# A change to a kernel

A Trainium2 kernel in raw Bass. Each change is traced through the code before it is run; then its result is given, and at the end why.

## The inputs

From the reference program:

~~~python
D_MODEL = 1024
BATCH = 1
SEQ = 256
DEPTH = 2
HEAD_DIM = 64
CHUNK = 64
FOX_HEADS = 4
FOX_BLOCK = 128
GLA_HEADS = 4
GLA_LOWRANK = 16
GLA_TAU = 16.0
RET_HEADS = 4
ROPE_THETA = 10000.0
SSD_HEADS = 8
SSD_GROUPS = 2
SSD_STATE = 64
SSD_CONV = 4
SSD_INNER = SSD_HEADS * HEAD_DIM
SSD_CONV_CH = SSD_INNER + 2 * SSD_GROUPS * SSD_STATE
FOX_W = FOX_HEADS * HEAD_DIM
GLA_W = GLA_HEADS * HEAD_DIM
RET_W = RET_HEADS * HEAD_DIM
N_BRANCH = 4
FFN_HIDDEN = ((8 * D_MODEL + 3 * 256 - 1) // (3 * 256)) * 256
NORM_EPS = 1e-6
IN_SPLITS = (FOX_W, FOX_W, FOX_W, FOX_HEADS,
             GLA_W, GLA_W, GLA_W, GLA_LOWRANK, GLA_W,
             RET_W, RET_W, RET_W, RET_W,
             SSD_INNER, SSD_CONV_CH, SSD_HEADS,
             N_BRANCH * D_MODEL)
N_IN = sum(IN_SPLITS)
N_BRANCHES = 4
BRANCH_WIDTH = D_MODEL // N_BRANCHES
MOBA_HEADS = 4
MOBA_HEAD_DIM = BRANCH_WIDTH // MOBA_HEADS
MOBA_BLOCK = 256
MOBA_TOPK = 3
Q_BLOCK = 128
CONV_WIDTH = 3
DIFF_HEADS = 4
def setup_inputs(seed=0):
    out = dict(first_inputs(seed))
    for name, value in second_inputs(seed + 1).items():
        if name != "x":
            out[name + "_2"] = value
    return out
def setup_inputs(seed=0):
    import zlib
    import numpy as np
    out = dict(_drawn_inputs(seed))
    spreads = {}
    factors = {'fox_qn': 3.825,
     'fox_kn': 5.695,
     'gla_norm': 2.858,
     'ret_norm': 2.851,
     'ssd_conv_b': 3.059,
     'diff_lambda_2': 2.89,
     'ssd_norm': 2.985,
     'diff_subln_g_2': 3.668,
     'pool_scale_2': 2.999,
     'ffn_norm_g_2': 2.861}
    for name, (base, spread) in spreads.items():
        noise = np.random.default_rng([zlib.crc32(name.encode()), seed]).standard_normal(out[name].shape)
        drawn = base * np.exp(spread * noise) if base else spread * noise
        out[name] = jnp.asarray(drawn.astype(out[name].dtype))
    for name, factor in factors.items():
        out[name] = (out[name] * factor).astype(out[name].dtype)
    return out
~~~

## The kernel

This version passes the check below. Parts that the changes do not touch are left out, as marked.

~~~python
import math
from contextlib import ExitStack
import numpy as np
import concourse.bass as bass
from concourse import mybir
F32 = mybir.dt.float32
F32R = mybir.dt.float32r
I32 = mybir.dt.int32
U32 = mybir.dt.uint32
ALU = mybir.AluOpType
ACT = mybir.ActivationFunctionType
AX = mybir.AxisListType.X
P = 128
D = 1024
S = 256
KT = D // P
NT = S // P
# ... lines 18 to 22 left out
NE = 8
MORE = (2 * S) // (P + 1)
JOBS = NE + MORE + 1
FB = 256
# ... lines 27 to 55 left out
    at = 0
# ... lines 57 to 61 left out
    return np.eye(P, dtype=np.float32)
# ... lines 63 to 78 left out
def parameter_block(v):
# ... lines 80 to 88 left out
    half = lambda m: np.concatenate([twice(m), none(1)], 2)
# ... lines 90 to 99 left out
    at, out = 0, []
# ... lines 101 to 123 left out
def block_chunks(wa, wb, wd):
    J = wa.shape[1] // FB
    both = np.concatenate([wa.reshape(D, J, FB), wb.reshape(D, J, FB)], 2).reshape(D, J * 2 * FB)
# ... lines 127 to 177 left out
def program(nc, a, out, stop=99):
    ctx = ExitStack()
    with ctx:
# ... lines 181 to 186 left out
        def sb(name, shape, dtype=F32, at=None):
            size = int(np.prod(shape[1:])) * 4
            if at is None:
                at = top[0]
                top[0] += size + (-size) % 32
                assert top[0] <= base + room, (name, top[0] - base, room)
            return nc.alloc_sbuf_tensor_at(name, shape, dtype, offset=at)
        ring_at = top[0]
# ... lines 195 to 202 stand in the diff
        g_at = top[0]
        gates = sb("gates", [P, NT, 4096])
# ... lines 205 to 211 left out
        rstd_row = sb("rstd_row", [P, S], at=u_at + 9216)
# ... lines 213 to 220 stand in the diff
        rope_t = sb("rope_t", [P, 3, NT, 8, 32], at=g_at + 8192)
        sq = sb("sq", [P, NT, 512], at=g_at + 16384)
        fgain = sb("fgain", [P, D], at=g_at + 16384)
        NC = max(v[0] + v[1] for v in CST.values())
        cst = sb("cst", [P, NC])
        def C(name, lo_=0, n=None):
            at, w = CST[name]
            return cst[:, at + lo_:at + (w if n is None else lo_ + n)]
# ... lines 229 to 239 left out
        nstat = sb("nstat", [P, 8])
# ... lines 241 to 250 left out
        E = sb("E", [P, 6, 256])
# ... lines 252 to 311 left out
        jobpos, jobgate = jobtab[:, 0:NT], jobtab[:, NT:2 * NT]
# ... lines 313 to 328 left out
        hnorm = sb("hnorm", [P, NT, D], at=g_at + 20480)
# ... lines 330 to 333 left out
        bank = [ctx.enter_context(nc.psum_tensor(f"bank{i}", [P, 512], F32)) for i in range(8)]
        X = [4, 5, 6, 7]
# ... lines 336 to 339 left out
        def sem(name):
            return ctx.enter_context(nc.semaphore(name))
        full = [sem(f"bank_full{i}") for i in range(8)]
        free = [sem(f"bank_free{i}") for i in range(8)]
# ... lines 344 to 352 left out
        par2_loaded, rows_out, bias_in, fgain_in, stored = (sem(n) for n in
            ("par2_loaded", "bias_rows_out", "bias_in", "final_gain_in", "stored"))
        narrow_loaded, tiles_set = sem("narrow_loaded"), sem("constant_tiles_set")
        tri_ready = sem("triangles_ready")
        strips_zeroed = sem("strips_zeroed")
        angles_ready, rot_ready, rates_ready = sem("angles_ready"), sem("rotary_ready"), sem("rates_ready")
        lam_summed, lam_exp = sem("lambda_sums"), sem("lambda_exp")
        first_in = [sem(f"first_weights_in{i}") for i in range(3)]
        first_hi, first_lo = sem("first_weights_hi"), sem("first_weights_lo")
        norm_rstd, norm_h, norm_hi = sem("norm_rstd"), sem("norm_rows"), sem("norm_hi")
        silu_done, ghi_done = sem("silu_done"), sem("gated_hi")
        first_block_done, side_ready, gate_scaled, product_ready, glo_done = (sem(n) for n in
            ("first_channels_done", "remainder_products_out", "gate_scaled", "gated_product_ready", "gated_lo"))
        diag_ready = sem("rstd_diagonal_ready")
        route_m, route_e = sem("route_max"), sem("route_exp")
        chosen_ready, routed = sem("chosen_ready"), sem("routed")
        router_rounded, router_split = sem("router_rounded"), sem("router_split")
        rows_gained = sem("rows_gained")
        pick_ready = sem("pick_ready")
        gather_hi = sem("gather_hi")
        normal_out, slots_zeroed, places_ready, slots_filled = (sem(n) for n in
# ... lines 374 to 379 stand in the diff
        dve_link, act_link, pool_link = sem("vector_link"), sem("scalar_link"), sem("pool_link")
        STEPS = dict(z_abs=1, z_log=1, decay=1, fox_ss=1, fox_rstd=1, fox_qn=1, z_hi=1, z_lo=1, rows_hi=1, kq_hi=8, cb_lo=1, fox_exp=4, fox_p=4,
                     gla_prod=1, gla_p=4, gate_tanh=2, br_ss=3, br_rstd=3, y_gla=1, y_ret=1, rope=1, ret_decay=4,
                     conv_out=3, conv_tanh=3, xbc=3, ssd_x=1, ssd_e=8, ssd_p=8, ssd_dx=2, z_tanh=1, y_ssd=1,
                     y_hi=5, merged=8, whole=4, m_hi=4,
                     moba_exp=4, moba_p=4, conv_in=1, dif_exp=8, dif_p=4, kq2_hi=4, y_split=1, d_ss=1, d_rstd=1, y_dif=1, y_conv=1,
                     y_hi_b=4, merged_b=8, whole_b=4, m_hi_b=4)
        T = {name: sem(name) for name in STEPS}
        def at(name, l, n=1):
# ... lines 389 to 407 left out
        def claim(key, *banks, streamed=False):
            for b in banks:
                uses[b] += 1
                USE[key, b] = uses[b]
                if not streamed:
                    fulls[b] += 1
                    FULL[key, b] = fulls[b]
# ... lines 415 to 424 left out
        for k in phases:
# ... lines 426 to 460 left out
            else:
                J = FFJ[k[0]]
                FFB[k] = ffb
                if k[0] == "moe":
# ... lines 465 to 469 left out
                    for j in range(J):
                        claim((k, "U", j), j % 2, streamed=True)
                        if j == J - 1:
                            claim((k, "next"), 2, 3)
                        claim((k, "T", j), j % 2)
                    claim((k, "D"), X[0], X[1], streamed=True)
                    JU, JF = [m - n for m, n in zip(uses, u0)], [m - n for m, n in zip(fulls, f0)]
                    HALF[k, "last"] = len(HALF) + 1
# ... lines 478 to 484 stand in the diff
                        claim((k, "U", j), 0, 1, 2, 3, streamed=True)
                    claim((k, "R"), X[3])
                    claim((k, "D"), *X, streamed=True)
                    HALF[k, "D"] = len(HALF) + 1
                    c += 3 * J
                    ffb += 2 * J
                    last_x = [(b, USE[(k, "D"), b] + 1) for b in X]
        END = c
        READY = dict(zip(phases, XREADY))
# ... lines 494 to 498 left out
        def use(key, b):
            return USE[key, b]
        def ev(key, b):
            return USE[key, b] + 1
        def fl(key, b):
            return FULL[key, b]
        def ybank(k, i):
            return X[i % 4] if k[0] == "mix1" else X[2] if i in (0, 2) else X[3]
        def yrow(k, kt, part):
            if k[0] == "mix2" and kt > 1:
                return yrows[kt // 2 - 1][part][:, kt % 2, :]
# ... lines 510 to 515 stand in the diff
            u0(0, 0, 0)
            u1(0, 0, 1)
# ... lines 518 to 543 left out
        def job_walk(eng, J, first, last, u0, tr, u1, dn, behind, late, after=lambda j: None):
# ... lines 545 to 571 left out
        def each_job(eng, job):
            job(0, True, False)
            eng.wait_ge(routed, 1)
            nj = eng.value_load(jobs_i[0:1, MORE + 1:MORE + 2], min_val=NE, max_val=NE + MORE)
            end = eng.value_load(jobs_i[0:1, MORE + 2:MORE + 3], min_val=NE - 1, max_val=NE + MORE - 1)
            with eng.Fori(1, end) as e:
                job(e, False, False)
            job(end, False, True)
            return nj
        block = ctx.enter_context(nc.Block())
        @block.sync
        def _(sp):
# ... lines 584 to 595 left out
            for c in range(END - 2):
                if c == 2:
                    sp.dma_start(cst[:, :], a["cst"]).then_inc(cst_loaded, 16)
# ... lines 599 to 605 left out
            def job(e, expert, before):
# ... lines 607 to 610 left out
            sp.wait_ge(routed, 1)
            nj = sp.value_load(jobs_i[0:1, MORE + 1:MORE + 2], min_val=NE, max_val=NE + MORE)
            with sp.Fori(1, NE) as e:
                job(e, e, e - 1)
            with sp.If(nj > NE):
                with sp.Fori(NE, nj) as e:
                    before, expert = (sp.value_load(jobs_i[0:1, bass.ds(e - NE + i, 1)], min_val=0, max_val=NE - 1) for i in range(2))
                    job(e, expert, before)
# ... lines 619 to 627 stand in the diff
            ident = ident_t[:, :]
            def tr(dst, src):
# ... lines 630 to 687 left out
            def norm(k, tiles):
# ... lines 689 to 699 left out
            def rest_of_norm(k):
                key = ("norm", k[1], k[0])
                pe.wait_ge(free[X[1]], ev(key, X[1]))
                if READY[key] is not None:
                    norm(key, (2, 3))
# ... lines 705 to 958 left out
            def mixer(k):
# ... lines 960 to 1016 left out
                for pos in range(2 * nb):
                    n, half = divmod(pos, 2)
# ... lines 1019 to 1062 left out
            def feed_forward(k, J):
                c0 = CH[k]
                def up(j, it, c, half):
                    if j == 0:
                        for i in (2, 3) if half else (0,):
                            pe.wait_ge(free[X[i]], ev(("norm", k[1], k[0]), X[i]))
                    s, h = (c0 + c) % RAW, (c0 + c) % HI
# ... lines 1070 to 1097 stand in the diff
                        pe.wait_ge(free[b], use((k, "R"), b))
                        pe.wait_ge(diag_ready, DENSE[k] + 1)
                        for t in range(NT):
                            last = mm(bank[b][:, t * P:t * P + P], C("ones"), diag[:, t, :], start=True, stop=True)
                        last.then_inc(full[b], 1)
                def down(j, it, c):
                    if j == 0:
                        for b in X:
                            pe.wait_ge(free[b], use((k, "D"), b))
                    pe.wait_ge(glo_done, FFB[k] + 2 * j + 2 + 4 * it)
                    gh, gl = gated(j)
# ... lines 1109 to 1114 stand in the diff
                for i in range(2):
                    b = 2 + i
                    pe.wait_ge(free[b], use((k, "gather"), b))
                    for m in range(4):
                        for t in range(NT):
                            last = mm(bank[b][:, m * P:m * P + P], hrow[:, t, (4 * i + m) * P:(4 * i + m + 1) * P],
                                      pick[:, t, :], start=t == 0, stop=t == NT - 1)
                    last.then_inc(full[b], 1)
            def scatter(k, J, nj):
                last = nj - 1
                def turned():
                    b = X[2]
                    pe.wait_ge(pick_ready, 2)
                    pe.wait_ge(free[b], use((k, "turned"), b))
# ... lines 1129 to 1140 stand in the diff
                s, h = c % RAW, c % HI
                pe.wait_ge(lo_ready, c + 1 + 6 * it + 3 * J * e)
                def part(m, n):
                    dst, first, final = bank[X[n]][:, :], j == 0 and m == 0, j == J - 1 and m == 1
                    w = slice(m * 1024 + n * 512, m * 1024 + n * 512 + 512)
                    mm(dst, ghi[:, m, j % 2, :], hi[:, h, w], start=first, stop=False)
                    mm(dst, glo[:, m, j % 2, :], hi[:, h, w], start=False, stop=False)
                    return mm(dst, ghi[:, m, j % 2, :], lo[:, s, w], start=False, stop=final)
# ... lines 1149 to 1154 stand in the diff
                        between()
                last.then_inc(w_used, 1)
            def expert_job(k, J, e, first, last):
                c0, per = CH[k] - 1, 3 * J
                def up(j, it, c, half):
                    b = j % 2
                    if half == 0:
                        pe.wait_ge(free[b], use((k, "U", j), b) + 2 * it + JU[b] * e)
                    if j == 0:
                        pe.wait_ge(free[2 + half], ev((k, "gather"), 2 + half) + JU[2 + half] * e)
# ... lines 1165 to 1190 left out
                def down(j, it, c):
# ... lines 1192 to 1194 left out
                    down_rows(k, J, j, it, c, e, None if j == J - 1 else e,
                              between=(lambda: turn_block(J - 1, 0)) if last and j == J - 2 else lambda: None)
# ... lines 1197 to 1199 left out
            for k, ready in zip(phases, XREADY):
# ... lines 1201 to 1207 left out
                else:
                    b = X[0]
                    pe.wait_ge(router_split, 1)
                    for kt in range(KT):
                        if kt % 2 == 0:
                            pe.wait_ge(free[X[kt // 2]], ev(("norm", k[1], "moe"), X[kt // 2]))
                        o = bank[b][0:NE, 0:S]
                        mm(o, router_hi[:, kt, :], xhi[:, kt, :], start=kt == 0, stop=False)
# ... lines 1216 to 1226 stand in the diff
                    for o, m in ((8, "triu"), (16, "ones")):
# ... lines 1228 to 1233 stand in the diff
        @block.scalar
        def _(act):
            links = [0]
            def link(ins):
                links[0] += 1
                ins.then_inc(act_link, 1)
                act.wait_ge(act_link, links[0])
            def go(dst, src, f, **kw):
                return nc.scalar.activation(dst, src, f, **kw)
            def conv(c, it=0, eo=0, per=0):
                if c >= END and not per:
                    return
                act.wait_ge(raw_full[c % RAW], 16 * (c // RAW + 1) + 16 * it + 16 * (per // RAW) * eo)
                if c >= HI:
                    act.wait_ge(w_used, c - HI + 1 + 6 * it + per * eo)
                go(hi[:, c % HI, :], raw[:, c % RAW, :], ACT.Copy).then_inc(hi_ready, 1)
            def conv_first(i):
                act.wait_ge(first_in[i] if i < 3 else raw_full[0], 16)
                w = slice(512 * i, 512 * i + 512)
                go(hi[:, 0, w], raw[:, 0, w], ACT.Copy).then_inc(first_hi if i < 3 else hi_ready, 1)
# ... lines 1254 to 1260 left out
            def norm(k, n, ready):
                def squares():
# ... lines 1263 to 1266 left out
                    for t in range(NT):
                        last[:] = [go(hnorm[:, t, :] if k[2] == "moe" else hrow[:, t, :], x[:, t, :], ACT.Square,
                                  accum_out=nstat[:, t:t + 1])]
                last = []
                def scale():
# ... lines 1272 to 1288 left out
                between = n > 0 and k[2] != "moe"
# ... lines 1290 to 1316 left out
            def softmax_exp(key, b, h, dst, done):
                act.wait_ge(free[b], ev(key, b))
                go(dst[:, 0:P], dst[:, 0:P], ACT.Exp, scale=-1.0, bias=small[:, 16 + 2 * h:17 + 2 * h], accum_out=small[:, 32 + h:33 + h])
                go(dst[:, P:3 * P], dst[:, P:3 * P], ACT.Exp, scale=-1.0, bias=small[:, 17 + 2 * h:18 + 2 * h],
                   accum_out=small[:, 36 + h:37 + h]).then_inc(done, 1)
            def evac(key, b, dst, src, f=ACT.Copy, **kw):
                go(dst, src, f, **kw).then_inc(free[b], 1)
            def gemm_out(k, n):
# ... lines 1325 to 1327 left out
                for t in range(NT):
# ... lines 1329 to 1331 left out
                    else:
                        o = (n - mixb) * 512
                        evac((k, "gemm", n), b, gates[:, t, o:o + 512], bank[b][:, :], ACT.Tanh,
                             scale=nstat[:, 6 + t:7 + t])
# ... lines 1336 to 1490 left out
            def round_merged(k, half):
                for i in (2 * half, 2 * half + 1):
                    b = mbank(k, i)
                    wait_full((k, "mT", i), b)
                    go(mhi[:, 2 * i:2 * i + 2, :], bank[b][:, :].rearrange("p (j t) -> p j t", j=2), ACT.Copy,
                       scale=0.5).then_inc(T["m_hi" if k[0] == "mix1" else "m_hi_b"], 1)
            def mixer(k):
# ... lines 1498 to 1517 left out
                if first:
                    for i in range(1, ny):
                        round_y(k, i)
                    for j in range(4 * ny):
                        if j % 4 == 0:
                            conv(c + j // 4 + 2)
# ... lines 1524 to 1526 left out
                for i in range(4):
                    conv(c + i + 2)
                    if i == 1:
                        round_merged(k, 1)
# ... lines 1531 to 1537 stand in the diff
                        else:
                            act.wait_ge(w_used, c0 + c + 1 + 6 * it)
# ... lines 1540 to 1545 stand in the diff
                    if j == J - 1:
                        rounded(j, it)
                def rounded(j, it):
                    for m in range(2):
                        act.wait_ge(product_ready, FFB[k] + 2 * j + m + 1 + 4 * it)
                        go(gated(j)[0][:, m, :, :].rearrange("p t n -> p (t n)"), gprod[:, m, :], ACT.Copy).then_inc(ghi_done, 1)
# ... lines 1552 to 1555 left out
            def gathered(k, e):
                for i in range(2):
                    b = 2 + i
                    act.wait_ge(full[b], fl((k, "gather"), b) + JF[b] * e)
                    go(xhi[:, 4 * i:4 * i + 4, 0:P], bank[b][:, :].rearrange("p (m n) -> p m n", m=4), ACT.Copy).then_inc(gather_hi, 1)
            def rows_done(k, J, o, e, by_half=False, halves=(0, 1)):
                for n in halves:
                    if by_half and n == 0:
# ... lines 1564 to 1570 stand in the diff
                    if not (last and j == J - 2):
                        conv(c0 + c + 2, it, e, per)
                def up_done(j, it, c):
                    conv(c0 + c + 2, it, e, per)
# ... lines 1575 to 1578 left out
                def turn(j, it):
                    b = j % 2
                    act.wait_ge(full[b], fl((k, "T", j), b) + it + JF[b] * e)
                    go(ghi[:, :, j % 2, :], bank[b][:, 0:FB].rearrange("p (a b) -> p a b", a=2), ACT.Copy).then_inc(ghi_done, 1)
# ... lines 1583 to 1593 left out
            eps1, eps2 = epst[:, 0:1], epst[:, 1:2]
# ... lines 1595 to 1599 left out
            for k, ready in zip(phases, XREADY):
# ... lines 1601 to 1607 left out
                else:
                    def normalised(t):
                        act.wait_ge(rows_gained, t + 1)
                        go(hnorm[:, t, :], hrow[:, t, :], ACT.Copy, scale=nstat[:, 4 + t:5 + t]).then_inc(rows_normal, 1)
# ... lines 1612 to 1614 left out
                    normalised(1)
                    gathered(k, 0)
# ... lines 1617 to 1627 stand in the diff
        def _(dve):
            links = [0]
            V = nc.vector
            def link(ins):
                links[0] += 1
                ins.then_inc(dve_link, 1)
                dve.wait_ge(dve_link, links[0])
            def conv(c, it=0, eo=0, per=0):
                if c >= END and not per:
                    return
                dve.wait_ge(hi_ready, c + 1 + 6 * it + per * eo)
                V.tensor_tensor(lo[:, c % RAW, :], raw[:, c % RAW, :], hi[:, c % HI, :].bitcast(F32),
                                ALU.subtract).then_inc(lo_ready, 1)
            def conv_first(i):
# ... lines 1642 to 1646 left out
                V.tensor_tensor(lo[:, 0, w], raw[:, 0, w], hi[:, 0, w].bitcast(F32), ALU.subtract).then_inc(first_lo if i < 3 else lo_ready, 1)
            def lo_tiles(b, hi_sem, hi_val, i, gain, row=lambda kt, part: (xhi, xlo)[part][:, kt, :]):
# ... lines 1649 to 1656 left out
            def add_to_x(k, n):
# ... lines 1658 to 1665 left out
                for t in range(NT):
                    b, xx = banks[2 * n + t], x[:, t, n * 512:n * 512 + 512]
                    V.tensor_tensor(xx, bank[b][:, :], xx, ALU.add).then_inc(free[b], 1)
            def norm(k, n, before=None):
# ... lines 1670 to 1672 left out
                if f is None:
                    moe = phases[-1][0] == "moe"
                    if not moe:
                        dve.wait_ge(norm_rstd, n + 1)
                    dve.wait_ge(fgain_in, 16)
# ... lines 1678 to 1684 stand in the diff
                if f == "moe":
                    dve.wait_ge(router_rounded, 1)
                    V.tensor_tensor(router_lo[:, :, :], router[:, :, :], router_hi[:, :, :].bitcast(F32), ALU.subtract).then_inc(router_split, 1)
                col = (lambda kt: cols1[:, l, kt:kt + 1]) if f == "mix1" else (lambda kt: cols1[:, l, 8 + kt:9 + kt]) if f == "ffn1" \
                    else (lambda kt: cols2[:, l, kt:kt + 1]) if f == "mix2" else (lambda kt: cols2[:, l, 8 + kt:9 + kt])
                if f == "moe":
                    conv(CH[f, l] + 1)
# ... lines 1692 to 1695 left out
                if n > 0 and f == "mix1":
                    dve.wait_ge(narrow_rounded, l + 1)
                    V.tensor_tensor(wsm_lo[:, l], wsm[:, l], wsm_hi[:, :, :].bitcast(F32), ALU.subtract).then_inc(narrow_split, 1)
# ... lines 1699 to 1725 left out
            def maxima(key, b, h, dst, near, far):
                wait_full(key, b)
                V.tensor_tensor_reduce(out=dst[:, 0:P], in0=bank[b][:, 0:P], in1=near, scale=-1.0, scalar=BIG, op0=ALU.add, op1=ALU.min,
                                       accum_out=small[:, 16 + 2 * h:17 + 2 * h])
                V.tensor_tensor_reduce(out=dst[:, P:3 * P], in0=bank[b][:, P:3 * P], in1=far, scale=-1.0, scalar=BIG, op0=ALU.add, op1=ALU.min,
                                       accum_out=small[:, 17 + 2 * h:18 + 2 * h]).then_inc(free[b], 1)
# ... lines 1732 to 1773 left out
            def convolved(k, i):
                l = k[1]
                dve.wait_ge(T["conv_tanh"], at("conv_tanh", l, i + 1))
                xx = E[:, 2 * i:2 * i + 2, :]
# ... lines 1778 to 2106 left out
            def feed_forward(k, J):
# ... lines 2108 to 2111 left out
                def up_done(j, it, c):
# ... lines 2113 to 2118 left out
                    def scaled(m):
                        for i, dst in ((2 * m + 1, gprod), (2 * m, silu)):
# ... lines 2121 to 2132 stand in the diff
                        dve.wait_ge(free[b], ev((k, "R"), b))
                        scaled(0)
                    scaled(1)
                    if j == J - 1:
                        products(j, it)
                def products(j, it):
# ... lines 2139 to 2141 left out
                    for m in range(2):
                        dve.wait_ge(ghi_done, f0 + 2 * j + m + 1 + 4 * it)
                        gh, gl = (part[:, m, :, :].rearrange("p t n -> p (t n)") for part in gated(j))
                        V.tensor_tensor(gl, gprod[:, m, :], gh.bitcast(F32), ALU.subtract).then_inc(glo_done, 1)
# ... lines 2146 to 2148 left out
                def up_begun(j, it, c):
                    conv(c0 + c + 2, it)
                    if j == 0:
                        dve.wait_ge(norm_rstd, NORMS["norm", k[1], k[0]] + 1)
                        for t in range(NT):
                            last = V.tensor_scalar(diag[:, t, :], ident_t[:, :], nstat[:, 4 + t:5 + t], None, ALU.mult)
                        last.then_inc(diag_ready, 1)
                walk(dve, J, up_begun, turn, up_done, down)
            def pick_first():
                for t in range(NT):
                    last = V.tensor_scalar(pick[:, t, :], C("slots"), jobpos[:, t, 0:1], nstat[:, 4 + t:5 + t], ALU.is_equal, ALU.mult)
                last.then_inc(pick_ready, 1)
# ... lines 2161 to 2168 stand in the diff
            def gathered(k, e, halves=(0, 1)):
                for i in halves:
                    b, rows = 2 + i, slice(4 * i, 4 * i + 4)
                    dve.wait_ge(gather_hi, 2 * e + i + 1)
                    V.tensor_tensor(xlo[:, rows, 0:P], bank[b][:, :].rearrange("p (m n) -> p m n", m=4),
# ... lines 2174 to 2183 stand in the diff
                    dve.wait_ge(rows_back, 16 * 2 * NT)
                dve.wait_ge(x_summed, p)
# ... lines 2186 to 2337 left out
                    last = V.tensor_scalar(lam[:, l, 3:4], C("ones", 0, 1), LAM_INIT[l], None, ALU.mult)
# ... lines 2339 to 2355 left out
            for k in phases:
# ... lines 2357 to 2363 left out
                else:
                    route(k)
                    nj = each_job(dve, lambda e, first, last: expert_job(k, FFJ["moe"], e, first, last))
# ... lines 2367 to 2374 left out
        def _(pool):
            G = nc.gpsimd
            links = [0]
            def link(ins):
                links[0] += 1
                ins.then_inc(pool_link, 1)
                pool.wait_ge(pool_link, links[0])
# ... lines 2382 to 2438 left out
            def expert_jobs(k):
# ... lines 2440 to 2450 left out
                def fetch_rows(e):
                    pool.dma_start(slot_i[:, :], slot_rows[bass.ds(e * P, P), 0:1]).then_inc(slot_in, 16)
                    pool.wait_ge(slot_in, 16 * e)
                    G.tensor_tensor(pulse[:, 1:2], pulse[:, 0:1], pulse[:, 0:1], ALU.add).then_inc(pulsed, 1)
                    pool.indirect_dma_start(xg[:, :], None, normal_rows, bass.IndirectOffsetOnAxis(slot_i[:, 0:1], 0)).then_inc(xg_in, 16)
                def job(e, first, last):
                    if not first:
                        for n in range(2):
                            pool.wait_ge(free[X[n]], ev((k, "D"), X[n]) + JU[X[n]] * (e - 1))
                        pool.dma_start(expert_rows[bass.ds((e - 1) * P, P), :], y[:, :]).then_inc(y_out, 16)
                        pool.wait_ge(y_out, 16 * e)
                        pool.wait_ge(pulsed, e)
                    if last:
                        G.tensor_tensor(pulse[:, 1:2], pulse[:, 0:1], pulse[:, 0:1], ALU.add).then_inc(pulsed, 1)
                    else:
                        if not first:
# ... lines 2467 to 2477 stand in the diff
                        pool.wait_ge(free[b], v)
                    pool.dma_start(biasT[:, :, :], bass.AP(scratch.tensor, 1, [[1, P], [384, 8], [1, S]])).then_inc(bias_in, 16)
# ... lines 2480 to 2483 left out
                elif k[0] == "norm" and k[2] == "moe":
# ... lines 2485 to 2487 left out
                    for t in range(NT):
                        G.tensor_tensor(hrow[:, t, :], x[:, t, :], mgain[:, :], ALU.mult).then_inc(rows_gained, 1)
# ... lines 2490 to 2509 left out
FFJ = {"ffn1": FH1 // FB, "ffn2": FH1 // FB, "moe": FH2 // FB}
# ... lines 2511 to 2530 left out
    arrays.update(cst=constants(), ident=identity(), onehot=bias_buckets(), poolw=pool_matrices(), ones8=np.ones((1, 8), np.float32))
# ... lines 2532 to 2543 left out
~~~

## The check

Each version is built for the chip and then run in the instruction-level simulator with its race detector on. The run must end, and the outputs must be finite and agree with the reference within bounds. A version can fail by a data race, a semaphore race, a deadlock, NaN or inf, wrong values, a read of memory that it has not written, or a refusal by the build. The simulator fills memory that was never written with NaN and refuses most reads of bytes that still belong to an earlier tile.

## Change 1, to the kernel above

~~~diff
--- before.py
+++ after.py
@@ -195,8 +195,8 @@
         raw = sb("raw", [P, RAW, 2048])
         lo = sb("w_lo", [P, RAW, 2048], F32R, at=ring_at)
         hi = sb("w_hi", [P, HI, 2048], F32R)
-        xboth = sb("xboth", [P, 2, 10, S], F32R)
-        xhi, xlo = xboth[:, 0, :, :], xboth[:, 1, :, :]
+        xboth = sb("xboth", [P, 10, 2, S], F32R)
+        xhi, xlo = xboth[:, :, 0, :], xboth[:, :, 1, :]
         x = sb("x", [P, NT, D])
         u_at = top[0]
         u = sb("u", [P, NT, 4096])
@@ -213,8 +213,13 @@
         side = sb("side", [P, 4, S], at=u_at + 10240)
         pick = sb("pick", [P, NT, P], at=u_at + 8192)
         pick_g = sb("pick_g", [P, NT, P], at=u_at + 9216)
-        pick_t = sb("pick_t", [P, NT, P], at=u_at + 10240)
+        pick_t = sb("pick_t", [P, NT, P], F32R, at=u_at + 10240)
         y = sb("y", [P, D], at=u_at + 11264)
+        y_hi = sb("y_hi", [P, D], F32R, at=u_at + 11264)
+        y_lo = sb("y_lo", [P, D], F32R, at=u_at + 28672)
+        last_gate = sb("last_gate", [P, NT], at=u_at + 26400)
+        squares4 = sb("squares4", [P, 2, NT], at=u_at + 26432)
+        inverse2 = sb("inverse2", [P, 2 * NT], at=u_at + 26464)
         mhi = sb("mhi", [P, KT, S], F32R, at=u_at + 4096)
         mlo = sb("mlo", [P, KT, S], F32R, at=u_at + 16384 + 4096)
         hrow = sb("hrow", [P, NT, D], at=g_at)
@@ -374,6 +379,8 @@
             ("normal_rows_out", "slots_zeroed", "places_ready", "slots_filled"))
         pulsed = sem("pool_pulsed")
         rows_normal, root_ready = sem("rows_normal"), sem("final_root_ready")
+        y_rounded, squared, base_ready, gained, inverse_ready, scaled = (sem(n) for n in
+            ("last_rows_rounded", "final_squares", "final_base_ready", "final_columns_gained", "final_inverse_ready", "final_columns_scaled"))
         slot_in, xg_in, y_out, rows_back, x_summed = (sem(n) for n in
             ("slot_in", "gathered_rows_in", "expert_rows_out", "expert_rows_back", "x_summed"))
         moe_gain_in = sem("moe_gain_in")
@@ -478,7 +485,7 @@
                     claim((k, "turned"), X[2])
                     for b in (2, 3):
                         uses[b], fulls[b] = uses[b] - 1, fulls[b] - 1
-                    claim((k, "scatter"), X[2], X[3], 2, 3)
+                    claim((k, "scatter"), X[3], 2, 3, X[2])
                     c += 2
                 else:
                     for j in range(J):
@@ -510,6 +517,7 @@
             return (xhi, xlo)[part][:, 8 + kt if kt < 2 else kt - 2, :]
         def branch_sem(k, j):
             return (w_used, CH[k] + 32 + j // 4 + 1) if j % 4 == 3 else (up_done, UPS[k, j])
+        SCATTER = ((X[3], 0, 0), (2, 1, 0), (3, 0, 1), (X[2], 1, 1))
         def strips(a):
             return zs[:, a].rearrange("p t (j s) -> p t s j", s=32)
         def walk(eng, J, u0, tr, u1, dn, middle=None, late=lambda: None):
@@ -619,9 +627,13 @@
             before = sp.value_load(jobs_i[0:1, bass.ds(nj - NE, 1)], min_val=0, max_val=NE - 1)
             fetch(c0 - 1, chunk(before, per - 1), nj, per)
             for t in range(NT):
-                sp.wait_ge(norm_h, t + 1)
-                sp.dma_start(out[t * P:t * P + P, :], hrow[:, t, :]).then_inc(stored, 16)
-            sp.wait_ge(stored, 16 * NT)
+                for n in (1, 0):
+                    if n == 1:
+                        sp.wait_ge(norm_h, t + 1)
+                    else:
+                        sp.wait_ge(scaled, t + 1)
+                    sp.dma_start(out[t * P:t * P + P, n * 512:n * 512 + 512], hrow[:, t, n * 512:n * 512 + 512]).then_inc(stored, 16)
+            sp.wait_ge(stored, 16 * 2 * NT)
         @block.tensor
         def _(pe):
             mm = nc.tensor.matmul
@@ -1070,28 +1082,20 @@
                     pe.wait_ge(lo_ready, c0 + c + 1 + 6 * it)
                     def channels(m, kk):
                         kt, w = 4 * half + kk, slice(kk * 512 + (m % 2) * FB + m // 2 * P, kk * 512 + (m % 2) * FB + m // 2 * P + P)
-                        both = bank[m][:, :].rearrange("p (a b) -> p a b", a=2)
                         if kt < KT - 1:
-                            mm(both, hi[:, h, w], xboth[:, :, kt, :], start=kt == 0, stop=False)
+                            mm(bank[m][:, :], hi[:, h, w], xboth[:, kt, :, :].rearrange("p a n -> p (a n)"), start=kt == 0, stop=False)
                             return mm(bank[m][:, 0:S], lo[:, s, w], xhi[:, kt, :], start=False, stop=False)
                         mm(bank[m][:, 0:S], lo[:, s, w], xhi[:, kt, :], start=False, stop=False)
-                        return mm(both, hi[:, h, w], xboth[:, :, kt, :], start=False, stop=True)
-                    if j == 0 and half == 0:
-                        for m in range(4):
-                            pe.wait_ge(free[m], use((k, "U", j), m))
+                        return mm(bank[m][:, :], hi[:, h, w], xboth[:, kt, :, :].rearrange("p a n -> p (a n)"), start=False, stop=True)
+                    for m in range(4):
+                        if half == 0:
+                            if j == 0 and m == 2:
+                                rest_of_norm(k)
+                            pe.wait_ge(free[m], use((k, "U", j), m) + 2 * it)
                         for kk in range(4):
-                            if kk == 2:
-                                rest_of_norm(k)
-                            for m in range(4):
-                                last = channels(m, kk)
-                    else:
-                        for m in range(4):
-                            if half == 0:
-                                pe.wait_ge(free[m], use((k, "U", j), m) + 2 * it)
-                            for kk in range(4):
-                                last = channels(m, kk)
-                            if half == 1 and m == 1:
-                                last.then_inc(first_block_done, 1)
+                            last = channels(m, kk)
+                        if half == 1 and m == 1:
+                            last.then_inc(first_block_done, 1)
                     last.then_inc(w_used, 1)
                     if j == 0 and half == 1:
                         b = X[3]
@@ -1109,6 +1113,9 @@
                     gemm_rows(X, c0 + c, lambda kk, t: (gh[:, kk, t, :], gl[:, kk, t, :]), j == 0, j == J - 1, it, by_half=j == J - 1,
                               middle=(lambda: next_norm(k)) if j == J - 1 else lambda: None)
                 walk(pe, J, lambda j, it, c: up(j, it, c, 0), lambda j, it: None, lambda j, it, c: up(j, it, c, 1), down)
+            def finite_products(widths):
+                for n in widths:
+                    mm(bank[X[3]][:, 0:n], C("ones"), cst[:, 0:n], start=True, stop=True)
             def gather(k):
                 pe.wait_ge(rows_gained, NT)
                 pe.wait_ge(pick_ready, 1)
@@ -1129,12 +1136,18 @@
                     for t in range(NT):
                         done = tr(bank[b][:, t * P:t * P + P], pick_g[:, t, :])
                     done.then_inc(full[b], 1)
-                down_rows(k, J, J - 1, 0, 0, nj, between=turned, by_half=True)
-                for b, (t, n) in zip((X[2], X[3], 2, 3), ((0, 0), (0, 1), (1, 0), (1, 1))):
-                    pe.wait_ge(free[b], use((k, "scatter"), b) + JU[b] * last)
+                def spread(n):
                     pe.wait_ge(free[X[n]], ev((k, "D"), X[n]) + JU[X[n]] * last)
-                    mm(bank[b][:, :], pick_t[:, t, :], y[:, n * 512:n * 512 + 512], start=True, stop=True).then_inc(full[b], 1)
-            def down_rows(k, J, j, it, o, e, job=None, between=lambda: None, by_half=False):
+                    if n == 0:
+                        pe.wait_ge(free[X[2]], ev((k, "turned"), X[2]))
+                    for b, t, half in SCATTER:
+                        if half == n:
+                            pe.wait_ge(free[b], use((k, "scatter"), b) + JU[b] * last)
+                            mm(bank[b][:, :], pick_t[:, t, :], y_hi[:, n * 512:n * 512 + 512], start=True, stop=False)
+                            mm(bank[b][:, :], pick_t[:, t, :], y_lo[:, n * 512:n * 512 + 512], start=False, stop=True).then_inc(full[b], 1)
+                down_rows(k, J, J - 1, 0, 0, nj, between=turned, by_half=True, late=lambda: spread(0))
+                spread(1)
+            def down_rows(k, J, j, it, o, e, job=None, between=lambda: None, by_half=False, late=lambda: None):
                 job = e - 1 if job is None else job
                 pe.wait_ge(free[j % 2], ev((k, "T", j), j % 2) + 2 * it + JU[j % 2] * job)
                 c = CH[k] - 1 + o
@@ -1149,6 +1162,8 @@
                 for i in range(2):
                     for r in range(2):
                         last = part(r, i) if by_half else part(i, r)
+                        if (i, r) == (1, 0):
+                            late()
                     if i == 0:
                         if by_half:
                             last.then_inc(half_done, 1)
@@ -1216,11 +1231,13 @@
                         mm(o, router_hi[:, kt, :], xlo[:, kt, :], start=False, stop=False)
                         last = mm(o, router_lo[:, kt, :], xhi[:, kt, :], start=False, stop=kt == KT - 1)
                     last.then_inc(full[b], 1)
+                    finite_products((256,))
                     pe.wait_ge(free[b], use((k, "router"), b))
                     for t in range(NT):
                         last = nc.tensor.transpose(bank[b][:, t * NE:t * NE + NE], lgT[0:NE, t * P:t * P + P], ident_t[0:NE, 0:NE])
                     last.then_inc(full[b], 1)
                     b = X[1]
+                    finite_products((512, 512))
                     pe.wait_ge(free[b], use((k, "rank"), b))
                     pe.wait_ge(chosen_ready, 1)
                     mm(bank[b][:, 0:8], C("triu"), chosen[:, 0, :], start=True, stop=True)
@@ -1228,6 +1245,7 @@
                         mm(bank[b][:, o:o + 8], C("ones"), chosen[:, 0, :], start=True, stop=False)
                         last = mm(bank[b][:, o:o + 8], C(m), chosen[:, 1, :], start=False, stop=True)
                     last.then_inc(full[b], 1)
+                    finite_products((512, 256))
                     gather(k)
                     nj = each_job(pe, lambda e, first, last: expert_job(k, FFJ["moe"], e, first, last))
                     scatter(k, FFJ["moe"], nj)
@@ -1531,7 +1549,8 @@
             def feed_forward(k, J):
                 c0 = CH[k]
                 def up_done(j, it, c):
-                    conv(c0 + c + 2, it)
+                    if j > 0:
+                        conv(c0 + c + 2, it)
                     for m in range(2):
                         if m == 0:
                             act.wait_ge(first_block_done, FFB[k] // 2 + j + 1 + 2 * it)
@@ -1540,6 +1559,8 @@
                         for i in (2 * m, 2 * m + 1):
                             last = go(side[:, i, :], bank[i][:, S:2 * S], ACT.Copy)
                         last.then_inc(side_ready, 1)
+                        if (j, m) == (0, 0):
+                            conv(c0 + c + 2, it)
                     for m in range(2):
                         act.wait_ge(gate_scaled, FFB[k] + 2 * j + m + 1 + 4 * it)
                         go(silu[:, m, :], silu[:, m, :], ACT.Silu).then_inc(silu_done, 1)
@@ -1564,7 +1585,10 @@
                         act.wait_ge(half_done, HALF[k, "last"])
                     else:
                         act.wait_ge(w_used, CH[k] - 1 + o + 1 + 3 * J * e)
-                    go(y[:, n * 512:n * 512 + 512], bank[X[n]][:, :], ACT.Copy).then_inc(free[X[n]], 1)
+                    if by_half:
+                        go(y_hi[:, n * 512:n * 512 + 512], bank[X[n]][:, :], ACT.Copy).then_inc(y_rounded, 1)
+                    else:
+                        go(y[:, n * 512:n * 512 + 512], bank[X[n]][:, :], ACT.Copy).then_inc(free[X[n]], 1)
             def expert_job(k, J, e, first, last):
                 c0, per = CH[k] - 1, 3 * J
                 def down(j, it, c):
@@ -1617,11 +1641,21 @@
                     nj = each_job(act, lambda e, first, last: expert_job(k, FFJ["moe"], e, first, last))
                     rows_done(k, FFJ["moe"], 0, nj, True)
                     link(go(nstat[:, 6:7], nstat[:, 4:5], ACT.Sqrt))
+                    for b, t, n in SCATTER:
+                        act.wait_ge(free[b], ev((k, "scatter"), b) + JU[b] * (nj - 1))
+                        half = slice(n * 512, n * 512 + 512)
+                        last = go(hnorm[:, t, half], x[:, t, half], ACT.Square, accum_out=squares4[:, n, t:t + 1])
+                        if n == 0:
+                            last.then_inc(squared, 1)
+                        else:
+                            link(last)
+                            act.wait_ge(base_ready, 1)
+                            go(inverse2[:, t:t + 1], squares4[:, 1, t:t + 1], ACT.Sqrt, scale=1.0 / D,
+                               bias=inverse2[:, 2 + t:3 + t]).then_inc(root_ready, 1)
                     for t in range(NT):
-                        for b in ((X[2], X[3]), (2, 3))[t]:
-                            act.wait_ge(free[b], ev((k, "scatter"), b) + JU[b] * (nj - 1))
-                        link(go(hrow[:, t, :], x[:, t, :], ACT.Square, accum_out=nstat[:, t:t + 1]))
-                        go(nstat[:, 4 + t:5 + t], nstat[:, t:t + 1], ACT.Sqrt, scale=1.0 / D, bias=eps1).then_inc(root_ready, 1)
+                        act.wait_ge(gained, t + 1)
+                        act.wait_ge(inverse_ready, t + 1)
+                        go(hrow[:, t, 0:512], hrow[:, t, 0:512], ACT.Copy, scale=inverse2[:, t:t + 1]).then_inc(scaled, 1)
             if phases[-1][0] != "moe":
                 norm(("norm", 0, None), n, last_x)
         @block.vector
@@ -1678,7 +1712,11 @@
                     for t in range(NT):
                         if moe:
                             dve.wait_ge(root_ready, t + 1)
-                            link(V.reciprocal(nstat[:, 4 + t:5 + t], nstat[:, 4 + t:5 + t]))
+                            V.reciprocal(inverse2[:, t:t + 1], inverse2[:, t:t + 1]).then_inc(inverse_ready, 1)
+                            dve.wait_ge(inverse_ready, t + 1)
+                            V.scalar_tensor_tensor(out=hrow[:, t, 512:D], in0=x[:, t, 512:D], scalar=inverse2[:, t:t + 1], in1=fgain[:, 512:D],
+                                                   op0=ALU.mult, op1=ALU.mult).then_inc(norm_h, 1)
+                            continue
                         V.scalar_tensor_tensor(out=hrow[:, t, :], in0=x[:, t, :], scalar=nstat[:, 4 + t:5 + t], in1=fgain[:, :],
                                                op0=ALU.mult, op1=ALU.mult).then_inc(norm_h, 1)
                     return
@@ -2121,12 +2159,14 @@
                             dve.wait_ge(free[i], ev((k, "U", j), i) + 2 * it)
                             last = V.tensor_tensor(dst[:, m, :], dst[:, m, :], rstd_row[:, :], ALU.mult)
                         last.then_inc(gate_scaled, 1)
-                    conv(c0 + c + 2, it)
+                    if j > 0:
+                        conv(c0 + c + 2, it)
                     added(0)
                     if j > 0:
                         scaled(0)
                     added(1)
                     if j == 0:
+                        conv(c0 + c + 2, it)
                         b = X[3]
                         wait_full((k, "R"), b)
                         V.tensor_copy(rstd_row[:, :], bank[b][:, 0:S]).then_inc(free[b], 1)
@@ -2161,8 +2201,8 @@
             def pick_last(k, e):
                 b = X[2]
                 for t in range(NT):
-                    last = V.tensor_scalar(pick_g[:, t, :], C("slots"), jobpos[:, t, bass.ds(e, 1)], jobgate[:, t, bass.ds(e, 1)],
-                                           ALU.is_equal, ALU.mult)
+                    V.tensor_copy(last_gate[:, t:t + 1], jobgate[:, t, bass.ds(e, 1)])
+                    last = V.tensor_scalar(pick_g[:, t, :], C("slots"), jobpos[:, t, bass.ds(e, 1)], None, ALU.is_equal)
                 last.then_inc(pick_ready, 1)
                 wait_full((k, "turned"), b)
                 V.tensor_copy(pick_t[:, :, :].rearrange("p t n -> p (t n)"), bank[b][:, 0:NT * P]).then_inc(free[b], 1)
@@ -2174,10 +2214,18 @@
                                     xhi[:, rows, 0:P].bitcast(F32), ALU.subtract).then_inc(free[b], 1)
             def scattered(k, e):
                 dve.wait_ge(x_summed, 4 * NT)
-                for b, (t, n) in zip((X[2], X[3], 2, 3), ((0, 0), (0, 1), (1, 0), (1, 1))):
-                    xx = x[:, t, n * 512:n * 512 + 512]
-                    dve.wait_ge(full[b], fl((k, "scatter"), b) + JF[b] * e)
-                    V.tensor_tensor(xx, bank[b][:, :], xx, ALU.add).then_inc(free[b], 1)
+                for n in range(2):
+                    half = slice(n * 512, n * 512 + 512)
+                    dve.wait_ge(y_rounded, n + 1)
+                    V.tensor_tensor(y_lo[:, half], bank[X[n]][:, :], y_hi[:, half].bitcast(F32), ALU.subtract).then_inc(free[X[n]], 1)
+                    if n == 1:
+                        dve.wait_ge(squared, NT)
+                        V.tensor_scalar(inverse2[:, 2:4], squares4[:, 0, :], 1.0 / D, 1e-6, ALU.mult, ALU.add).then_inc(base_ready, 1)
+                    for b, t, m in SCATTER:
+                        if m == n:
+                            dve.wait_ge(full[b], fl((k, "scatter"), b) + JF[b] * e)
+                            V.scalar_tensor_tensor(out=x[:, t, half], in0=bank[b][:, :], scalar=last_gate[:, t:t + 1], in1=x[:, t, half],
+                                                   op0=ALU.mult, op1=ALU.add).then_inc(free[b], 1)
             def returned(p):
                 t, i, n = p // 4, p // 2 % 2, slice(p % 2 * 512, p % 2 * 512 + 512)
                 if p == 0:
@@ -2467,11 +2515,15 @@
                             for b in (2, 3):
                                 pool.wait_ge(full[b], fl((k, "next"), b) + JF[b] * (e - 1))
                         fetch_rows(e + 1)
-                each_job(pool, job)
+                nj = each_job(pool, job)
                 for t in range(NT):
                     for i in range(2):
                         pool.indirect_dma_start(back[i][:, t, :], None, expert_rows,
                                                 bass.IndirectOffsetOnAxis(back_i[:, t, i:i + 1], 0)).then_inc(rows_back, 16)
+                pool.wait_ge(fgain_in, 16)
+                for b, t, n in SCATTER[0:NT]:
+                    pool.wait_ge(free[b], ev((k, "scatter"), b) + JU[b] * (nj - 1))
+                    G.tensor_tensor(hrow[:, t, 0:512], x[:, t, 0:512], fgain[:, 0:512], ALU.mult).then_inc(gained, 1)
             for k, ready in zip(phases, XREADY):
                 if k[0] == "norm" and k[2] == "mix2" and k[1] == 0:
                     for b, v in ready:
~~~

### Trace

1. Hunks in order.
 - `xboth` goes from [P,2,10,S] to [P,10,2,S], with `xhi`/`xlo` re-sliced.
 - `pick_t` becomes F32R. New views: `y_hi` on `y`'s bytes, `y_lo` at u_at+28672, `last_gate` 26400, `squares4` 26432, `inverse2` 26464.
 - Six new semaphores.
 - The scatter claim is reordered, and `SCATTER` is added.
 - The sync queue stores halves, with `stored` at 64.
 - PE `up`: the special nest for `j == 0 and half == 0` is removed and `rest_of_norm(k)` moves to `m == 2`.
 - PE: `finite_products` on bank X[3]; `spread(n)` with a `late` callback inside `down_rows`.
 - ACT and DVE `up_done`: `conv(c0 + c + 2, it)` moves for j == 0.
 - ACT: `y_hi` rounding, squares by half, final scaling of the left half.
 - DVE: reciprocal into `inverse2`, right half of the output, `pick_last` without the gate, new `scattered`.
 - Pool: left half times `fgain`.

2. Layout. `xboth[:, kt, :, :]` is 2 × 256 adjacent elements, so `p a n -> p (a n)` gives 512 columns: hi in 0..255, lo in 256..511. This matches the old `both` view, and 512 fp32 fills one 2 KiB bank. `xhi[:, kt, :]` remains a contiguous row of 256. The printed uses `xhi[:, 4*i:4*i+4, 0:P]` stay three-dimensional. Closed for the printed lines.

3. New views. `last_gate` covers 26400..26408, `squares4` 26432..26448, `inverse2` 26464..26480, `y_lo` 28672..32768. They are mutually disjoint and inside `u`'s 32768 bytes. `mlo` (20480..28672) belongs to the mixers, which are over by then. Aliases among lines 313 to 333 are left out and cannot be judged.

4. Scatter claim. The same four banks are each claimed once, so every USE and FULL value is unchanged. X[2] is claimed for "turned" and then for "scatter". JU[X[2]] and JU[X[3]] are 0, because the job claims cover 0, 1, 2, 3, X[0], X[1].

5. Can `late` deadlock? In `down_rows` with `by_half`, i=0 runs part(0,0), part(1,0), then `half_done`. At i=1, part(0,1) is followed by `spread(0)`, which waits for free[X[0]]. That comes from DVE's `y_lo` subtraction after `y_rounded` ≥ 1, from ACT's `y_hi` copy after `half_done`. DVE also needs `x_summed` 8, fed by rows returned from earlier jobs; Pool's last job waits only on D of e-1. No edge leads back to part(1,1). `y_rounded` 2 needs the final `w_used`, which follows `spread(0)`. The chain is acyclic.

6. Does `pick_t` reach PE before X[3]'s first product? `pe.wait_ge(free[X[2]], ev((k, "turned"), X[2]))` precedes it, and DVE raises that count with the copy into `pick_t`. `last_gate` is written before the `pick_ready` increment, and DVE resumes after `wait_full((k, "turned"), b)`, which PE raised after `pick_ready` 2. Its later read as a scalar pointer is ordered. The last D evacuation adds one to free[X[n]], now from DVE rather than ACT, so the count is kept.

7. Final norm. ACT squares X[3] (t0,n0) and bank 2 (t1,n0), giving `squared` = 2. DVE then writes `inverse2[:, 2:4]` = squares/D + 1e-6 and raises `base_ready`. ACT squares n=1 with `link`, then takes Sqrt(sq1/D + base). DVE waits `root_ready` t+1, inverts, raises `inverse_ready` and waits on it itself. Pool writes `hrow[:, t, 0:512]` and raises `gained`; ACT waits for both `gained` and `inverse_ready` before scaling in place. The stores wait `norm_h` and `scaled`; 4 × 16 = 64 matches `16 * 2 * NT`. The arithmetic is the RMS norm split in two. The issuer of the `fgain` load is left out.

8. `finite_products` writes X[3] with start and stop both true. PE has already waited free[X[3]] at kt=6 in the router, and X[3]'s next claimed user is the scatter, also with `start=True`. No reader falls between. Whether `cst` has 512 columns is left out.

9. ACT and DVE `conv` at j=0. PE half 1 needs chunk c0+1, while the moved call makes c0+3, and on DVE c0+2 comes from the first half's trip. Nothing PE needs for `first_block_done` depends on the moved call.

10. PE `up` at j=0, half=0. The printed waits at the top are `for i in (2, 3) if half else (0,)`, hence only free[X[0]], and then `lo_ready` ≥ c0+1. The evacuation of one X bank supplies two kt rows: the router code waits `free[X[kt // 2]]`. So X[0] covers kt 0,1 and X[1] covers kt 2,3. The wait for X[1] is inside `rest_of_norm`: `pe.wait_ge(free[X[1]], ev(key, X[1]))`.
 - Old order: kk=0 and kk=1 for all four m (kt 0,1), `rest_of_norm` at kk=2, then kt 2,3.
 - New order: m=0 runs kk=0,1,2,3. At kk=2, kt = 4*0+2 = 2, and the matmul reads `xboth[:, 2, :, :]` and `xhi[:, 2, :]`. `rest_of_norm` is called only at m == 2. So m=0 and m=1 read kt 2 and 3, eight matmuls, before PE waits for X[1].

11. Does another wait cover those reads? `free[m]` for m=0,1 concerns banks 0 and 1 and their earlier users, not X[1]. Free[X[0]] is raised after the kt 0,1 rows. Could `lo_ready` ≥ c0+1 do it? The conversions run two chunks ahead: ACT's last calls in the mixer, `conv(c + i + 2)` with c+3 = c0-1, produce c0+1, and DVE's first `up` call makes c0+2. Chunk c0 is therefore converted before the norm's rows are written, and the count is already met. The norm conversion shown, `conv(CH[f, l] + 1)`, is only for "moe". Parts of the DVE norm are left out, but no printed line orders X[1]'s rows before m=0.

12. Consequence. ACT writes the rounded part of rows 2,3 and DVE the remainder, while PE reads them on its own queue. The Trainium skill's overview says engines run in parallel and synchronise only through semaphores, so unsynchronised access is a hazard. This holds in every ffn phase, at j=0. The stale bytes are finite rows from the preceding mixer, so an unordered pair precedes any NaN. Half 1 is covered: `rest_of_norm` has run by then and the top waits for X[2] and X[3].

13. Weighing. The tail rewrite closes on its semaphores. The missing X[1] wait is met in the first feed-forward, long before the router, and does not depend on timing for a detector that follows ordering. The forecast is a data race on rows 2 and 3 of `xboth`, with hidden norm lines as the main doubt.

Verdict before the run: it fails with a data race (chance of passing: 12 in 100).

### Result

The version failed with a data race.

~~~text
RaceCondition: Single-core race (core 0)
READ(xboth_52) without proper synchronization with prior op WRITE(xboth_52) which is Activation instruction #179, but this READ is only synchronized with Activation instructions through #178.
Prior Instruction I-10935 : ACT Activation wait:S[bank_full5]>=16 out=[dt.float32r@xboth_52_set+1024:[[5120, 128], [1, 256]]] in=[dt.float32@bank5_set:[[512, 128], [1, 256]], 0, dt.float32@par_82_set+10:[[512, 128], [1, 1]], 0] func=ActivationFunctionType.Copy 
Current Instruction I-3100 :  PE Matmult out=[dt.float32@bank0_set:[[512, 128], [1, 512]]] in=[dt.float32r@xboth_52_set+1024:[[5120, 128], [1, 512]], dt.float32r@w_hi_51_set+5120:[[6144, 128], [1, 128]]] start_tensor_calc=False stop_tensor_calc=False tile_size=(128, 128) tile_position=(0, 0) 
~~~

## Trying a fix

Steps 10 to 12 found it: offset 1024 in `xboth_52` is row 2 × 512, written by ACT #179 from bank 5, X[1], and read by PE at bank 0 (m=0, kk=2). A repair must supply X[1]'s wait before m=0 and can leave `rest_of_norm` at `m == 2`.

~~~diff
--- before.py
+++ after.py
@@ -1077,5 +1077,5 @@
                 def up(j, it, c, half):
                     if j == 0:
-                        for i in (2, 3) if half else (0,):
+                        for i in (2, 3) if half else (0, 1):
                             pe.wait_ge(free[X[i]], ev(("norm", k[1], k[0]), X[i]))
                     s, h = (c0 + c) % RAW, (c0 + c) % HI
~~~

The added wait asks for the same count as the one in `rest_of_norm`, which sufficed for kt 2 and 3 in the old order. It cannot close a cycle: the old nest also met it before any increment of this half. No count or space changes. The remaining risk is a second fault in the rewritten tail, which the early stop hid, above all the bytes of `y_lo` and the small views beside left-out tiles. Chance of passing: 82 in 100.

The patched version passed the check.

The run confirms that ordering the first half after the evacuation of `X[1]` is enough in the simulator; the patched version was not run on a chip. It adds a little more order than needed: the products of `m` = 0 on `kt` 0 and 1 now wait as well. A wait just before `kk` = 2 of `m` = 0 is enough, so a repair need not come before all of `m` = 0, as the try says. The norm lines that raise `free[X[1]]` are left out, so that this count follows both writes of rows 2 and 3 rests on the passing runs and not on printed code. The hidden second fault that the forecast feared did not show.

## Why change 1 failed

What decides the case is that a wait guards only the products behind it in PE's order. Before the change, `kk` ran outside `m`, so `rest_of_norm` at `kk == 2` came ahead of every product on `kt` 2 and 3. The Trainium skill's overview calls unsynchronised access to the same memory a real hazard, so a chip could read old rows; not run.

The trace in hindsight. The forecast of a data race was right, and steps 10 and 11 decided it.

Step 5 is false in "Pool's last job waits only on D of e-1". The job also has `pool.wait_ge(y_out, 16 * e)` and `pool.wait_ge(pulsed, e)`. Both counts are raised by Pool's own earlier instructions, so the conclusion of that step stands.

Step 12 guessed that the stale bytes are finite. The message settles the doubt of steps 11 and 13 about the hidden norm lines. The patched version settles, for the simulator, the aliases of step 3 and the width of `cst` in step 8.

To carry over. When a loop nest over operand rows and output banks is interchanged, list for each wait the first product that reads the rows it guards, and check that this wait, or another that orders the same rows, still comes before it in the new order.
